# A change to a kernel

A Trainium2 kernel in raw Bass. Each change is traced through the code before it is run; then its result is given, and at the end why.

## The inputs

From the reference program:

~~~python
D_MODEL = 2048
BATCH = 1
SEQ = 256
DEPTH = 1
N_MIXERS = 3
D_FF = 4 * D_MODEL
D_PLE = 256
NORM_EPS = 1e-6
LN_EPS = 1e-5
NEG = -1e30
NSA_HEADS = 16
NSA_KV_HEADS = 4
NSA_HPG = NSA_HEADS // NSA_KV_HEADS
NSA_HEAD_DIM = D_MODEL // NSA_HEADS
NSA_CMP_LEN = 32
NSA_CMP_STRIDE = 16
NSA_CMP_HIDDEN = NSA_HEAD_DIM
NSA_SEL_LEN = 64
NSA_SEL_TOPK = 16
NSA_SEL_LOCAL = 2
NSA_WINDOW = 512
NSA_Q_BLOCK = 32
NSA_FORCE = 1e9
NSA_IN_WIDTH = NSA_HEADS * NSA_HEAD_DIM + 6 * NSA_KV_HEADS * NSA_HEAD_DIM + 3 * NSA_HEADS
CONV_WIDTH = 31
CONV_INNER = D_MODEL
GLA_HEADS = 4
GLA_DK = D_MODEL // 2 // GLA_HEADS
GLA_DV = D_MODEL // GLA_HEADS
GLA_GATE_RANK = 16
GLA_GATE_NORM = 16.0
GLA_CHUNK = 64
GLA_IN_WIDTH = 2 * GLA_HEADS * GLA_DK + 2 * GLA_HEADS * GLA_DV + GLA_GATE_RANK
N_MIXERS_2 = 4
HEAD_DIM = 64
N_HEADS = D_MODEL // HEAD_DIM
N_KV_HEADS = N_HEADS // 4
GQA_GROUP = N_HEADS // N_KV_HEADS
WINDOW = 128
Q_BLOCK = 128
DIFF_HEADS = D_MODEL // (2 * HEAD_DIM)
def setup_inputs(seed=0):
    out = dict(first_inputs(seed))
    for name, value in second_inputs(seed + 1).items():
        if name != "x":
            out[name + "_2"] = value
    return out
def setup_inputs(seed=0):
    import zlib
    import numpy as np
    out = dict(_drawn_inputs(seed))
    spreads = {}
    factors = {'norm_mix': 6.166,
     'norm_ffn': 9.225,
     'norm_ple': 200.0,
     'nsa_cmp_pos_k': 22.749,
     'nsa_cmp_pos_v': 35.265,
     'swa_sinks_2': 3.333,
     'p': 8.0,
     'ple_w_proj': 8.0,
     'ple_w_gate': 8.0}
    for name, (base, spread) in spreads.items():
        noise = np.random.default_rng([zlib.crc32(name.encode()), seed]).standard_normal(out[name].shape)
        drawn = base * np.exp(spread * noise) if base else spread * noise
        out[name] = __import__('jax').numpy.asarray(drawn.astype(out[name].dtype))
    for name, factor in factors.items():
        out[name] = (out[name] * factor).astype(out[name].dtype)
    return out
~~~

## The kernel

This version passes the check below. Parts that the changes do not touch are left out, as marked.

~~~python
from contextlib import ExitStack
import numpy as np
P = 128
S = 256
D = 2048
DT = D // P
QT = S // P
EPS = 1e-6
NEG = -1e30
HEADS, KVG, HPG = 16, 4, 4
CL, CS = 32, 16
NCMP = (S - CL) // CS + 1
# ... lines 13 to 33 left out
LEAD = 3
AHEAD = LEAD + 2
BLK = 8
# ... lines 37 to 43 left out
for _c, _n in enumerate(CHUNKS2):
    STAGES += [(f"up{_c}", 2 * _n, 16), (f"dn{_c}", 8, _n)]
PB, UB, ZB = {}, {}, {}
# ... lines 47 to 49 left out
for _name, _n, _k in STAGES:
    PB[_name], UB[_name], ZB[_name] = _p, _u, _z
# ... lines 52 to 56 left out
    _p += 1 if _name == "misc" else _blocks // BLK
    _u += _n
    _z += NZ.get(_name, _n)
NPIECE = _p
UB["end"] = _u
def columns(widths):
    at, out = 0, {}
    for name, width in widths:
        out[name] = (at, at + width)
        at += width
    return out, at
CO, NCONST = columns([("ident", P), ("mask", 2 * P), ("cmask", QT * CS), ("cvalid", QT * CS), ("sel", NB)])
# ... lines 69 to 81 stand in the diff
    for b, (j, k) in enumerate(order(n, K, mixed, **first)):
        if k == K - 1:
            at.setdefault(b // BLK, []).append(j)
    return at
# ... lines 86 to 101 left out
WO_FIRST = [(f, h) for f in range(2) for h in range(6)] + [(f, h) for f in range(2) for h in (6, 7)]
ATT_PIECES = 32 + len(WO_FIRST)
def due(at, last, step, i):
    now = [3 * g + b for g in range(3) for b in range(3) if at[step][b] is not None and 8 * g + at[step][b] == i]
    return now + [9 + b for b in range(3) if last[step][b] == i]
def swa_due(step, i):
    return due(SWA_AT, SWA_AT_LAST, step, i)
# ... lines 109 to 114 left out
class Steps:
    def __init__(self, eng, sem, base=0):
        self.eng, self.sem, self.n = eng, sem, base
    def __call__(self, ins):
        self.n = self.n + 1
        ins.then_inc(self.sem, 1)
        self.eng.wait_ge(self.sem, self.n)
def program(nc, xT, pT, wstream, consts, setup, params, grows, xrows, out):
# ... lines 123 to 126 left out
    AX = mybir.AxisListType.X
    ds = bass.ds
    bias_rows = nc.dram_tensor("bias_rows", [SWA_HEADS, RB], F32)
    with ExitStack() as ctx:
        def sb(name, shape, dt=F32):
            return ctx.enter_context(nc.sbuf_tensor(name, shape, dt))
        def sem(name):
            return ctx.enter_context(nc.semaphore(name))
# ... lines 135 to 147 left out
        bias = sb("bias", [P, 3, 4, 2 * P])
# ... lines 149 to 157 left out
        small = sb("small", [P, 6, 16])
        psum = [ctx.enter_context(nc.psum_tensor(f"bank{i}", [P, 512], F32)) for i in range(8)]
        bflat = bias[:, :, :, :].rearrange("p m a b -> p (m a b)")
# ... lines 161 to 179 left out
        yN = y[:, :, :].rearrange("p a b -> p (a b)").rearrange("p (t d) -> p t d", t=QT)
        xN = x[:, :, :].rearrange("p a b -> p (a b)").rearrange("p (t d) -> p t d", t=QT)
        gfrow, g3row = bflat[:, 4 * S:4 * S + D], bflat[:, 4 * S:4 * S + D]
# ... lines 183 to 188 stand in the diff
        gjunk = Sm[:, 4 * S:4 * S + QT * WIDE].rearrange("p (t c) -> p t c", t=QT)
        ssqA, ssqB = (nrm[:, 4 * i:4 * i + 4, :].rearrange("p a b -> p (a b)").rearrange("p (t f) -> p t f", t=QT) for i in range(2))
        nvar, nrs, nvar2, rs3c = (nrm[:, 8 + i, :] for i in range(4))
        mx, nmx, sums, esk, tot, coef = (small[:, i, :] for i in range(6))
# ... lines 193 to 205 left out
        def part(buf, t, h):
# ... lines 207 to 213 left out
        in_x = [sem(f"in_x{i}") for i in range(BLK)]
# ... lines 215 to 222 left out
        sum_ready, sum_step, var_ready, root_ready, rs_ready = (
            sem(n) for n in ("sum_ready", "sum_step", "var_ready", "root_ready", "rs_ready"))
# ... lines 225 to 232 left out
        nsa = {n: sem(f"nsa_{n}") for n in (
            "scores", "max", "step", "shift", "exp", "inverse", "scaled", "turned", "pt_act", "pt_dve", "o_done", "o_hi", "o_ready")}
        swa = {n: sem(f"swa_{n}") for n in (
            "scores", "max", "step", "shift", "sinkdiff", "exp", "sinkexp", "inverse", "scaled",
            "turned", "pt_act", "pt_dve", "o_done", "o_hi", "o_ready")}
# ... lines 238 to 250 stand in the diff
        up_c0, up_step, up_conv, up_sig, up_gated, up_h, up_hi, up_ready = (
# ... lines 252 to 258 stand in the diff
        def nsa_block(n):
            t, e0, e1 = NSA_BLOCKS[n % 3]
            return n // 3, t, e0, e1, Sm[:, n % 3 * 8 * P:(n % 3 + 1) * 8 * P].rearrange("p (e k) -> p e k", e=e1 - e0)
# ... lines 262 to 273 left out
        def swa_bias(g, e):
            m = (2 * g + e % 2) % 4
            return bias[:, m, e // 2, ::-1] if m < 3 else pAf[:, e // 2, ::-1]
# ... lines 277 to 279 left out
        def swa_out(buf, n, part):
            g, t, _, _, _ = swa_block(n)
            return buf[:, HPG * g:HPG * g + HPG, part, t * P:t * P + P]
        block = ctx.enter_context(nc.Block())
        @block.sync
        def _(sp):
# ... lines 286 to 288 left out
            for i in range(1, BLK):
# ... lines 290 to 304 left out
            for t in range(QT):
                for f in range(4):
                    sp.wait_ge(fin_out, 4 * t + f + 1)
                    w = slice(f * WIDE, f * WIDE + WIDE)
                    sp.dma_start(out[:, t, w], xN[:, t, w]).then_inc(out_done, 16)
            sp.wait_ge(out_done, 16 * 4 * QT)
# ... lines 311 to 317 stand in the diff
                    s = (p0 + q) % SLOTS
                    pe.wait_ge(lo_ready, p + (q + 1))
                    def bank(j):
                        if banks == 2:
                            return psum[(u0 + j % 2) % 4]
                        return psum[(u0 + j) % 4 + (j // 4 % 2 * 4 if banks == 8 else 0)]
                    def arrive(j, k):
                        if k == 0 and free:
                            free(j)
                        elif k == 0:
                            pe.wait_ge(z_ready, u + (j - 3 if banks == 8 and j >= 4 else j + 3 if banks == 2 and j >= 2 else j + 1))
                        if ready and j == 0:
# ... lines 330 to 343 stand in the diff
                        return last
                    if narrow:
                        for i, (j, k) in enumerate(piece):
                            arrive(j, k)
                            m = moving(j, k)
                            nc.tensor.matmul(bank(j)[:, 0:S], whi[:, s, cols(i)], m[:, 0, :], start=(k == 0), stop=False)
                            nc.tensor.matmul(bank(j)[:, 0:S], whi[:, s, cols(i)], m[:, 1, :], start=False, stop=False)
                            last = nc.tensor.matmul(bank(j)[:, 0:S], wlo[:, s, cols(i)], m[:, 0, :], start=False, stop=(k == K - 1))
# ... lines 352 to 363 stand in the diff
            def norm():
                pe.wait_ge(acc_step, BLK)
                nc.tensor.matmul(psum[4][:, 0:S], ones[:, :], acc[:, :], start=True, stop=True).then_inc(sum_ready, 1)
            def spread_rs(n):
                pe.wait_ge(diag_ready, n)
                nc.tensor.matmul(psum[4][:, 0:S], ones[:, :], acc[:, :], start=True, stop=True).then_inc(sum_ready, 1)
            def rows_group(p, p0, u, u0, K, src, ready=None, between={}, upper=False):
# ... lines 371 to 373 left out
                for k in range(K):
                    if ready:
                        pe.wait_ge(*ready(k))
                    if k % 2 == 0:
                        pe.wait_ge(lo_ready, p + (k // 2 + 1))
                    s, w = (p0 + k // 2) % SLOTS, slice(k % 2 * WIDE, k % 2 * WIDE + WIDE)
                    for t in range(QT):
                        tok = slice(t * P, t * P + P)
                        bank = psum[(u0 + t) % 4 + (4 if upper else 0)]
                        nc.tensor.matmul(bank[:, :], src[:, k, 0, tok], whi[:, s, w], start=(k == 0), stop=False)
                        nc.tensor.matmul(bank[:, :], src[:, k, 0, tok], wlo[:, s, w], start=False, stop=False)
                        last = nc.tensor.matmul(bank[:, :], src[:, k, 1, tok], whi[:, s, w], start=False, stop=(k == K - 1))
# ... lines 386 to 412 left out
            def natural(p, u, src, between={}, pitch=1, ready=None, banks=None):
                for k in range(DT):
# ... lines 415 to 419 left out
                    if ready:
                        pe.wait_ge(*ready(k))
# ... lines 422 to 520 left out
            def compress(i):
                b, l0 = divmod(i * BLK, CL)
                piece = PB["cv"] + 2 * i
                pe.wait_ge(lo_ready, piece + 1)
# ... lines 525 to 684 left out
            def out2(f):
# ... lines 686 to 701 left out
                if f == 3:
# ... lines 703 to 706 left out
                    last.then_inc(wo2_half, 1)
# ... lines 708 to 720 left out
            def half_piece(q, t, js, between=None):
# ... lines 722 to 724 left out
                for k, j in blocks:
                    if t:
                        pe.wait_ge(a4_ready, k + 1)
                    else:
                        pe.wait_ge(post_half_lo, k + 1)
                        if k == 0:
                            pe.wait_ge(z_ready, UB["up0"] + j + 1)
# ... lines 732 to 782 left out
            for c, n in enumerate(CHUNKS2):
                up, dn = f"up{c}", f"dn{c}"
                def hidden2(it, **more):
                    units(it * 8 + PB[up], PB[up], it * 4 + UB[up], UB[up], 4, DT, lambda j, k: A[:, k, :, :],
# ... lines 787 to 793 stand in the diff
                    p = it * n + f * n // 2 + PB[dn]
                    s0 = PB[dn] + f * n // 2
                    u, u0 = it * 4 + 2 * f + UB[dn], 2 * f + UB[dn]
                    for t in range(QT):
                        pe.wait_ge(z_ready, u + t + 1)
                    def rows_of(k, t):
                        s, w = (s0 + k // 2) % SLOTS, slice(k % 2 * WIDE, k % 2 * WIDE + WIDE)
                        tok = slice(t * P, t * P + P)
                        bank = psum[(u0 + t) % 4]
# ... lines 803 to 834 left out
        def _(dve):
# ... lines 836 to 840 left out
            def body(p, p0, u, u0, zu, z0, n, K, late=None, lag=1, skip=0, short=0, between={}, dst=None, direct=None, add=False,
                     hold=0, mixed=0, **first):
                at = ends(n, K, mixed, **first)
                count = n * K // BLK
                for q in range(LEAD, count + max(AHEAD, LEAD + lag)):
                    if AHEAD + skip <= q < count + AHEAD - short:
                        split_lo(p + q, (p0 + q) % SLOTS)
                    if q - LEAD - 1 in between:
                        between[q - LEAD - 1]()
                    if late:
                        for j in at.get(q - LEAD - lag - hold, []):
                            if hold == 0 or j < 4:
                                late(j)
                        for j in at.get(q - LEAD - lag, []):
                            if hold and j >= 4:
                                late(j)
                    for j in at.get(q - LEAD, []):
                        dve.wait_ge(piece_used, p + (SLOTS + q - LEAD + 1))
                        bank = psum[(u0 + j) % 4]
                        if direct:
                            direct(j).then_inc(z_ready, 1)
                            continue
                        if not dst:
                            dve.wait_ge(z_used, zu + (j + 1))
                        if add:
                            steps(V.tensor_tensor(dst(j), dst(j), bank[:, 0:S], ALU.add))
                            V.tensor_tensor(dst(j), dst(j), bank[:, S:2 * S], ALU.add).then_inc(z_ready, 1)
                            continue
                        V.tensor_reduce(dst(j) if dst else z[:, (z0 + j) % 4, :],
                                        bank[:, :].rearrange("p (h c) -> p c h", h=2), AX, ALU.add).then_inc(z_ready, 1)
            steps = Steps(dve, sum_step)
            def rsqrt(dst, var, n):
                dve.wait_ge(root_ready, n)
                steps(V.reciprocal(dst, dst))
# ... lines 875 to 880 stand in the diff
                dve.wait_ge(var_ready, n)
                return rsqrt(dst, acc[:, :], n)
# ... lines 883 to 886 left out
            def column_norm(var, ssq_of, dst, n):
                steps(V.tensor_reduce(var, ssq_of, AX, ALU.add))
                V.tensor_scalar(var, var, 1.0 / D, EPS, ALU.mult, ALU.add).then_inc(var_ready, 1)
                dve.wait_ge(var_ready, n)
                return rsqrt(dst, var, n)
# ... lines 892 to 900 left out
            def rows_body(p, p0, per, groups, evac, between={}, short=0):
                for q in range(LEAD, per * groups + AHEAD):
                    if AHEAD <= q < per * groups + AHEAD - short:
                        split_lo(p + q, (p0 + q) % SLOTS)
# ... lines 905 to 910 left out
            def tiles_lo(dst, name, f, hi_sem, ready):
                for d in range(4 * f, 4 * f + 4):
                    dve.wait_ge(hi_sem, d + 1)
                    V.scalar_tensor_tensor(dst[:, d, 1, :], psum[4 + d % 4][:, 0:S], gain(name, d), dst[:, d, 0, :].bitcast(F32),
                                           ALU.mult, ALU.subtract).then_inc(ready, 1)
# ... lines 916 to 930 left out
            nsa_step, cmp_step = Steps(dve, nsa["step"]), Steps(dve, c_step)
            def nsa_maxima(n):
# ... lines 933 to 937 left out
                for e in range(e0, e1):
                    V.tensor_tensor_reduce(probs[:, e - e0, :], nsa_score(t, e0, e), mask[:, (1 - t) * P:], 1.0, -3e38,
                                           ALU.add, ALU.max, mx[:, 8 * t + e:8 * t + e + 1]).then_inc(nsa["max"], 1)
# ... lines 941 to 983 left out
            def half_split_lo(h, ready):
                w = slice(h * WIDE, h * WIDE + WIDE)
                V.tensor_tensor(wlo[:, 0, w], raw[:, 0, w], whi[:, 0, w].bitcast(F32), ALU.subtract).then_inc(ready, 1)
# ... lines 987 to 1000 left out
            V.tensor_tensor(bflat[0:NBUCK, 1024:1024 + RB], psum[6][0:SWA_HEADS, 0:RB],
                            bflat[0:NBUCK, SO["band"][0]:SO["band"][1]], ALU.add).then_inc(table_row, 1)
# ... lines 1003 to 1010 left out
            def blocks_c(b, pos):
                dve.wait_ge(z_used, 4 + ZB["kv"] + 4 * b + 4)
                src = kvc[:, b, :, :].rearrange("p g (m s) -> p s g m", s=CS)
                for half in range(2):
                    emb = par[:, PO[pos][0] + CS * half:PO[pos][0] + CS * half + CS].unsqueeze(2).to_broadcast([P, CS, NCMP])
                    for g in range(KVG):
                        V.tensor_tensor(blkf[:, CS * half:CS * half + CS, g, :], src[:, :, g, half:half + NCMP], emb,
                                        ALU.add).then_inc(blk_step, 1)
# ... lines 1019 to 1030 left out
            for q in range(AHEAD, 15 + AHEAD):
                split_lo(p + q, (p + q) % SLOTS)
                if q in (6 + LEAD, 14 + LEAD):
                    b = (q - LEAD) // 8
                    dve.wait_ge(piece_used, SLOTS + p + 8 * b + 7)
                    V.tensor_reduce(csum[:, b, :], psum[(u + b) % 4][0:2 * NB, 0:2 * P].rearrange("p (h f) -> p f h", h=2),
                                    AX, ALU.add).then_inc(z_ready, 1)
# ... lines 1038 to 1057 left out
            V.tensor_reduce(z[0:3 * HEADS, ZB["misc"] % 4, :], psum[u % 4][0:3 * HEADS, :].rearrange("p (h c) -> p c h", h=2),
                            AX, ALU.add).then_inc(z_ready, 1)
# ... lines 1060 to 1069 left out
            def wo_in(f):
                dve.wait_ge(in_xr, 16)
                for t in range(QT):
                    w = slice(f * WIDE, f * WIDE + WIDE)
                    V.tensor_tensor(xN[:, t, w], xN[:, t, w], psum[(UB["wo"] + 2 * f + t) % 4][:, :], ALU.add).then_inc(z_ready, 1)
            p = PB["q"]
            for i in range(ATT_PIECES + 2):
# ... lines 1077 to 1092 left out
                if i < 32 and i % 2:
# ... lines 1094 to 1096 left out
                    V.tensor_reduce(z[:, (ZB["q"] + j) % 4, :], psum[(UB["q"] + j % 2) % 4][:, :].rearrange("p (h c) -> p c h", h=2),
                                    AX, ALU.add).then_inc(z_ready, 1)
# ... lines 1099 to 1114 left out
            def chunk(c, first=0):
# ... lines 1116 to 1118 left out
                def fd_in(it, f):
                    for t in range(QT):
                        dst = xN[:, t, ds((it * 2 + f) * WIDE, WIDE)]
                        V.tensor_tensor(dst, dst, psum[(UB[fd] + 2 * f + t) % 4][:, :], ALU.add).then_inc(z_ready, 1)
# ... lines 1123 to 1147 left out
            def gate_in(f):
                w = slice(f * WIDE, f * WIDE + WIDE)
                for t in range(QT):
                    dve.wait_ge(z_ready, 4 + UB["gate"] + 2 * f + t + 1)
                    steps(V.tensor_tensor(sig[:, t, :], sig[:, t, :], yN[:, t, w], ALU.mult))
                    V.tensor_tensor(yN[:, t, w], xN[:, t, w], sig[:, t, :], ALU.add).then_inc(ple_x, 1)
# ... lines 1154 to 1160 left out
            def norms_k2():
# ... lines 1162 to 1166 left out
                V.tensor_scalar(nvar2, nvar2, EPS, None, ALU.add).then_inc(var_ready, 1)
                dve.wait_ge(var_ready, 5)
# ... lines 1169 to 1176 left out
            st = Steps(dve, swa["step"])
            def swa_maxima(n):
# ... lines 1179 to 1186 left out
                for e in range(e0, e1):
                    V.tensor_tensor_reduce(probs[:, e - e0, :], swa_score(t, e0, e), swa_bias(g, e)[:, (1 - t) * P:], 1.0, -3e38,
                                           ALU.add, ALU.max, mx[:, 8 * t + e:8 * t + e + 1]).then_inc(swa["max"], 1)
# ... lines 1190 to 1194 left out
            def swa_inverse(n):
# ... lines 1196 to 1200 left out
                V.reciprocal(coef[:, c], tot[:, c]).then_inc(swa["inverse"], 1)
# ... lines 1202 to 1209 left out
            def out2_in(t, f):
                dve.wait_ge(in_g1, 16)
                dve.wait_ge(wo2_sq, 2 * f + t + 1)
# ... lines 1213 to 1215 left out
            for i in range(ATT_PIECES + 2):
# ... lines 1217 to 1224 left out
                if i + LEAD >= AHEAD:
                    split_lo(p + i + LEAD, (p + i + LEAD) % SLOTS)
                if i < 32 and i % 2:
# ... lines 1228 to 1230 left out
                    V.tensor_reduce(z[:, (ZB["q2"] + j) % 4, :], psum[(UB["q2"] + j % 2) % 4][:, :].rearrange("p (h c) -> p c h", h=2),
                                    AX, ALU.add).then_inc(z_ready, 1)
# ... lines 1233 to 1237 left out
            for i in range(13):
                if i >= 2:
                    split_lo(p + i + LEAD, (p + i + LEAD) % SLOTS)
# ... lines 1241 to 1255 stand in the diff
                w = slice(f * WIDE, f * WIDE + WIDE)
                V.scalar_tensor_tensor(xN[:, t, w], yN[:, t, w], frs[:, t:t + 1], xN[:, t, w], ALU.mult, ALU.add).then_inc(post_x, 1)
            def post_lo(d):
# ... lines 1259 to 1261 left out
            def split_next(q):
                split_lo(PB["up0"] + q, (PB["up0"] + q) % SLOTS)
# ... lines 1264 to 1270 left out
            post_add(0, 0)
# ... lines 1272 to 1276 left out
            post_add(1, 0)
            post_add(0, 1)
            for d in range(4):
                post_lo_half(d, 1)
# ... lines 1281 to 1290 stand in the diff
                steps(column_norm(xvar, xssq, xrs, 8))
                diagonal(xrs)
            def conv(i, slot):
                dve.wait_ge(up_c0, i + 1)
                w = [par[:, ds(i * 3 + (PO["conv"][0] + k), 1)] for k in range(3)]
                V.scalar_tensor_tensor(tA[:, slot, :], ub[:, slot, 1:S + 1], w[1], c0[:, slot % 2, :], ALU.mult,
                                       ALU.add).then_inc(up_step, 1)
                dve.wait_ge(up_step, i + 1)
                V.scalar_tensor_tensor(tB[:, slot, :], ub[:, slot, 2:S + 2], w[2], tA[:, slot, :], ALU.mult,
                                       ALU.add).then_inc(up_conv, 1)
            t0 = 0
            for c, n in enumerate(CHUNKS2):
                up, dn = f"up{c}", f"dn{c}"
                def hidden2(**more):
                    body(PB[up], PB[up], UB[up], UB[up], ZB[up], ZB[up], 2 * n, DT, lambda j: conv(2 * t0 + j, j % 4), **more)
                if c == 0:
                    hidden2(mixed=1, first=BY_TILE, skip=9 - AHEAD, between={0: post_norm, NORM_AT["up0"] - 1: lambda: take_rs(4, 0)})
                else:
                    hidden2()
                def down2_in(it, f):
                    for t in range(QT):
# ... lines 1312 to 1315 left out
                        else:
                            V.tensor_tensor(dst, dst, bank, ALU.add).then_inc(z_ready, 1)
                def down2(it, short=0):
                    for q in range(LEAD, n + AHEAD):
                        if AHEAD <= q < n + AHEAD - short:
# ... lines 1321 to 1329 left out
                        down2(it)
                else:
# ... lines 1332 to 1338 stand in the diff
                w = slice(3 * WIDE, 4 * WIDE)
                if t == 0:
                    dve.wait_ge(dn_half, 1)
                else:
                    dve.wait_ge(piece_used, SLOTS + NPIECE)
# ... lines 1344 to 1354 stand in the diff
                for f in range(4):
                    w = slice(f * WIDE, f * WIDE + WIDE)
                    V.scalar_tensor_tensor(xN[:, t, w], lastg[:, t, :] if f == 3 else yN[:, t, w], frs[:, c], xN[:, t, w],
                                           ALU.mult, ALU.add).then_inc(fin_out, 1)
        @block.scalar
        def _(act):
            C = nc.scalar
            def warm(function):
                C.activation(scratch[:, :], ones[:, 0:1], function)
            def split_hi(i, s, lap):
                act.wait_ge(raw_landed[s], lap)
                act.wait_ge(piece_used, i + 1)
                C.copy(whi[:, s, :], raw[:, s, :]).then_inc(hi_ready, 1)
            def split(p, p0, i, per, it):
                q = p0 + i
                split_hi(p + i, q % SLOTS, (it * (per // SLOTS) + (q // SLOTS + 1)) * 16)
            def body(p, p0, it, n, K, each=None, late=None, skip=0, short=0, between={}, hold=0, mixed=0, lag=2, **first):
                at = ends(n, K, mixed, **first)
                count = n * K // BLK
                for q in range(LEAD, count + max(AHEAD, LEAD + lag)):
                    if AHEAD + skip <= q < count + AHEAD - short:
                        split(p, p0, q, count, it)
                    if q - LEAD - 1 in between:
# ... lines 1378 to 1388 stand in the diff
                    if AHEAD <= q < pieces + AHEAD - short:
                        split(p, p0, q, pieces, it)
                    if q - LEAD in between:
                        between[q - LEAD]()
            def tiles_hi(dst, name, f, turned, hi_sem):
                for d in range(4 * f, 4 * f + 4):
                    act.wait_ge(turned, d + 1)
                    C.activation(dst[:, d, 0, :], psum[4 + d % 4][:, 0:S], ACT.Copy, scale=gain(name, d)).then_inc(hi_sem, 1)
            def squares(src, f, out_ssq, sq_sem, i0=0, per=QT):
                for t in range(QT):
                    i = i0 + per * f + t
                    if i >= 2:
                        act.wait_ge(sq_sem, i - 1)
                    C.activation(gjunk[:, t, :], src[:, t, f * WIDE:f * WIDE + WIDE], ACT.Square,
                                 accum_out=out_ssq[:, t, f:f + 1]).then_inc(sq_sem, 1)
            def load_bias(m):
                windows = bass.AP(tensor=bias_rows, offset=4 * m * RB + 1, ap=[[1, P], [RB, 4], [1, 2 * P]])
                act.dma_start(bias[:, m % 4, :, :] if m % 4 < 3 else pAf, windows).then_inc(bias_in[m % 4], 16)
            def nsa_exp(n):
                _, t, e0, e1, probs = nsa_block(n)
                act.wait_ge(nsa["shift"], n + 1)
                for e in range(e0, e1):
                    i = 8 * t + e
                    last = C.activation(probs[:, e - e0, :], probs[:, e - e0, :], ACT.Exp, bias=nmx[:, i:i + 1],
                                        accum_out=sums[:, i:i + 1])
                last.then_inc(nsa["exp"], 1)
            def nsa_copy(n):
                act.wait_ge(nsa["turned"], 2 * turn_of(n) + 1)
                C.copy(turned_to(n, 0), psum[6][:, :].rearrange("p (e q) -> p e q", e=4)).then_inc(nsa["pt_act"], 1)
            def nsa_hi(n):
                g, t, _, _, _ = nsa_block(n)
                act.wait_ge(nsa["o_done"], 2 * g + 2 - t)
                C.copy(swa_out(H, n, 0), psum[4 + t][:, :].rearrange("p (r q) -> p r q", r=HPG)).then_inc(nsa["o_hi"], 1)
            def cmp_exp(g):
                act.wait_ge(c_shift, g + 1)
                C.activation(cprob[:, :, :, :], cprob[:, :, :, :], ACT.Exp).then_inc(c_exp, 1)
            def cmp_copy(g):
                act.wait_ge(nsa["turned"], 2 * (4 * g + CMP_TURN) + 1)
                C.copy(pcT[:, 0, :, :], psum[6][0:NPAD, :].rearrange("p (r q) -> p r q", r=HPG)).then_inc(nsa["pt_act"], 1)
# ... lines 1428 to 1433 stand in the diff
            act.dma_start(bflat[0:NBUCK, 0:NSETUP], setup).then_inc(in_s, 16)
            act.wait_ge(ones_set, 1)
            warm(ACT.Square)
            act.wait_ge(in_g, 16)
            for i in range(BLK + AHEAD):
                if i < BLK:
                    act.wait_ge(in_x[i], 16)
                    for t in (2 * i, 2 * i + 1):
                        C.activation(A[:, t, 0, :], x[:, t, :], ACT.Copy, scale=gain("g_mix", t)).then_inc(x0_hi, 1)
                        if t == 0:
                            act.wait_ge(half_landed, 16)
                            C.copy(whi[:, 0, 0:WIDE], raw[:, 0, 0:WIDE]).then_inc(half_hi, 1)
                if i == 0:
                    act.wait_ge(raw_landed[0], 16)
                    C.copy(whi[:, 0, WIDE:], raw[:, 0, WIDE:]).then_inc(hi_ready, 1)
                else:
                    split(0, 0, i, 0, 0)
                for b in (2 * (i - BLK), 2 * (i - BLK) + 1) if BLK <= i < BLK + 4 else ():
                    C.activation(y[:, 2 * b:2 * b + 2, :], x[:, 2 * b:2 * b + 2, :], ACT.Square).then_inc(x0_sq, 1)
            act.wait_ge(in_c, 16)
            def project(st, it, **more):
                body(it * 8 + PB[st], PB[st], it, 4, DT, **more)
            project("kv", 0, between={NORM_AT["kv"]: lambda: root(1, rs[:, :])})
            act.wait_ge(table_row, 1)
            act.dma_start(bias_rows.ap(), bflat[0:SWA_HEADS, 1024:1024 + RB]).then_inc(rows_out, 16)
            act.wait_ge(a0_ready, DT)
            act.wait_ge(x0_sq, BLK)
            act.dma_start(x[:, :, :].rearrange("p a b -> p (a b)"), xrows).then_inc(in_xr, 16)
            def blocks_hi(b):
                act.wait_ge(blk_step, 8 * b + 8)
                C.copy(blks[:, b, :, 0, :], blkf[:, :, :, :].rearrange("p l g n -> p l (g n)")).then_inc(blk_hi, 1)
# ... lines 1465 to 1510 left out
            def hidden(c, it, **more):
                ff, _, o = chunk_at(c)
                def relu_squared(j):
                    i = c * 16 + it * 4 + j
                    act.wait_ge(z_used, c * 16 + it * 4 + (4 + ZB["ff0"] + j + 1))
                    C.activation(tA[:, j, :], zr[:, j, :], ACT.Relu).then_inc(ff_relu, 1)
                    act.wait_ge(ff_relu, i + 1)
                    C.activation(part(H, it * 4 + j, 0), tA[:, j, :], ACT.Square).then_inc(ff_hi, 1)
# ... lines 1519 to 1536 left out
            for k in range(2):
                C.copy(pA[:, k, 0, :], tC[:, k, :]).then_inc(p_hi, 1)
# ... lines 1539 to 1541 left out
            def proj_in(f):
                act.wait_ge(z_ready, 4 + UB["proj"] + 2 * f + 1)
                C.copy(yN[:, 1, f * WIDE:f * WIDE + WIDE], psum[(UB["proj"] + 2 * f + 1) % 4 + f // 2 * 4][:, :]).then_inc(z_ready, 1)
            rows_body(PB["proj"], PB["proj"], 0, 4, {f: lambda f=f: proj_in(f) for f in range(4)})
            chunk(FF_CHUNKS - 1)
            def gate_sigmoid(f):
# ... lines 1548 to 1551 left out
                for t in range(QT):
                    C.activation(sig[:, t, :], psum[(UB["gate"] + 2 * f + t) % 4][:, :], ACT.Sigmoid,
                                 scale=nrs[:, t:t + 1]).then_inc(z_ready, 1)
# ... lines 1555 to 1582 left out
            def swa_exp(n):
# ... lines 1584 to 1595 left out
                C.activation(esk[:, c], esk[:, c], ACT.Exp).then_inc(swa["sinkexp"], 1)
            def swa_copy(n):
                act.wait_ge(swa["turned"], 2 * n + 1)
                C.copy(swa_turned_to(n, 0), psum[6][:, :].rearrange("p (e q) -> p e q", e=4)).then_inc(swa["pt_act"], 1)
            def swa_hi(n):
                g, t, _, _, _ = swa_block(n)
                act.wait_ge(swa["o_done"], 2 * g + 2 - t)
                C.copy(swa_out(A, n, 0), psum[4 + t][:, :].rearrange("p (r q) -> p r q", r=HPG)).then_inc(swa["o_hi"], 1)
            def square(t, f):
                if t == 0 and f == 3:
                    act.wait_ge(wo2_half, 1)
                else:
                    act.wait_ge(piece_used, SLOTS + PB["wo2"] + (WO_FIRST.index((f, 7)) + 1 if f < 2 else 8 * f + 8))
                if f:
                    act.wait_ge(wo2_sq, 2 * f + t - 1)
                C.activation(junk[:, t, :], psum[(UB["wo2"] + 2 * f + t) % 4][:, :], ACT.Square, accum_out=ssq[:, t, f:f + 1]).then_inc(wo2_sq, 1)
            def square_x(t, f):
# ... lines 1613 to 1616 left out
                C.activation(junk[:, i % 2, :], xN[:, t, f * WIDE:f * WIDE + WIDE], ACT.Square, accum_out=xssq[:, t, f:f + 1]).then_inc(post_sq, 1)
            def post_hi_of(d):
                act.wait_ge(post_turned, d + 1)
                C.activation(A[:, d, 0, :], psum[4 + d % 4][:, 0:S], ACT.Copy, scale=gain("g2", d)).then_inc(post_hi, 1)
            warm(ACT.Exp)
            for i in range(ATT_PIECES + 2):
                if i + LEAD >= AHEAD:
# ... lines 1624 to 1638 left out
            for i in range(13):
# ... lines 1640 to 1644 left out
                if 3 <= i < 11:
                    t, w = i % QT, slice((i - 3) // QT * WIDE, (i - 3) // QT * WIDE + WIDE)
                    C.activation(xN[:, t, w], xN[:, t, w], ACT.Copy, scale=rs3c[:, t:t + 1]).then_inc(x_scaled, 1)
# ... lines 1648 to 1654 stand in the diff
                tok = slice(t * P, t * P + P)
                act.wait_ge(post_turned if t else half_turned, d + 1)
                C.activation(A[:, d, 0, tok], psum[4 + d][:, tok], ACT.Copy, scale=gain("g2", d)).then_inc(post_hi if t else post_half_hi, 1)
# ... lines 1658 to 1664 stand in the diff
                post_hi_half(d, 1)
            square_x(1, 0)
            for q in range(2, 8):
# ... lines 1668 to 1672 left out
            for c, n in enumerate(CHUNKS2):
                up, dn = f"up{c}", f"dn{c}"
                def tap(j):
                    act.wait_ge(z_used, 4 + ZB[up] + j + 1)
                    C.activation(c0[:, j % 2, :], ub[:, j % 4, 0:S], ACT.Copy,
                                 scale=par[:, ds(PO["conv"][0] + 3 * (2 * t0 + j), 1)]).then_inc(up_c0, 1)
                def tail(j):
                    if j % 2 == 0:
                        act.wait_ge(up_conv, 2 * t0 + j + 1)
                        C.activation(tC[:, j % 4, :], tB[:, j % 4, :], ACT.Sigmoid).then_inc(up_sig, 1)
                    else:
# ... lines 1684 to 1690 stand in the diff
                if n == CH:
                    with act.Fori(0, 2) as it:
                        body(it * n + PB[dn], PB[dn], it, 8, n)
                else:
                    def square3(t, f):
                        act.wait_ge(z_ready, 4 + UB[dn] + 2 * f + t + 1)
                        C.activation(zr[:, 2 * t:2 * t + 2, :].rearrange("p a b -> p (a b)"), yN[:, t, f * WIDE:f * WIDE + WIDE], ACT.Square,
                                     accum_out=ssq[:, t, f:f + 1]).then_inc(dn_sq, 1)
# ... lines 1699 to 1703 left out
                        if f and f < 4 and h == 0:
                            for t in range(QT):
                                square3(t, f - 1)
# ... lines 1707 to 1713 stand in the diff
            G = nc.gpsimd
            pool.sem_inc(z_used, 4)
            G.memset(ones[:, :], 1.0).then_inc(ones_set, 1)
# ... lines 1717 to 1721 left out
            for b in range(1, BLK):
# ... lines 1723 to 1725 left out
                G.tensor_tensor(y[:, 0:2, :], y[:, 0:2, :], y[:, 2 * b:2 * b + 2, :], ALU.add).then_inc(acc_step, 1)
            pool.wait_ge(acc_step, BLK - 1)
            G.tensor_tensor(acc[:, :], y[:, 0, :], y[:, 1, :], ALU.add).then_inc(acc_step, 1)
# ... lines 1729 to 1783 left out
            for c, n in enumerate(CHUNKS2):
                up, dn = f"up{c}", f"dn{c}"
                def preact(j):
                    take(UB[up], ZB[up], j, mul(ub[:, j % 4, 2:S + 2], rs[:, :]))
# ... lines 1788 to 1795 left out
                    G.tensor_tensor(zr[:, slot + 1, :], tC[:, slot, :], tB[:, slot + 1, :], ALU.mult).then_inc(up_h, 1)
                def product_lo(i):
                    pool.wait_ge(up_h, t0 + i + 1)
                    pool.wait_ge(up_hi, t0 + i + 1)
                    G.tensor_tensor(part(H, i, 1), zr[:, 2 * i % 4 + 1, :], part(H, i, 0).bitcast(F32), ALU.subtract).then_inc(up_ready, 1)
                for i in range(n):
                    preact(2 * i)
                    if i:
                        product_lo(i - 1)
                    preact(2 * i + 1)
                    gated(i)
                    product(i)
                product_lo(n - 1)
                t0 += n
            pool.wait_ge(in_g3, 16)
            for f in range(3):
                w = slice(f * WIDE, f * WIDE + WIDE)
                for t in range(QT):
                    pool.wait_ge(dn_sq, 2 * f + t + 1)
                    G.tensor_tensor(yN[:, t, w], yN[:, t, w], g3row[:, w], ALU.mult).then_inc(dn_pooled, 1)
def tiled(w, mixed=0, **first):
    k, n = w.shape
    tiles = w.reshape(k // P, P, n // P, P).transpose(2, 0, 1, 3)
    return ordered(tiles, mixed, **first)
def ordered(tiles, mixed, **first):
    unit, kt = zip(*order(*tiles.shape[:2], mixed, **first))
    return tiles[list(unit), list(kt)]
def kernel(**inp):
# ... lines 1824 to 1830 left out
    cut = [D + i * kvw for i in range(7)]
# ... lines 1832 to 1839 left out
    def rows_out(w):
        by_piece = rows(w).reshape(4, BLK, BLK, P, P)
        first, half = zip(*WO_FIRST)
# ... lines 1843 to 1856 left out
    up, down = a["ffn_w_up_2"][0], a["ffn_w_down_2"][0]
# ... lines 1858 to 1900 left out
~~~

## The check

Each version is built for the chip and then run in the instruction-level simulator with its race detector on. The run must end, and the outputs must be finite and agree with the reference within bounds. A version can fail by a data race, a semaphore race, a deadlock, NaN or inf, wrong values, a read of memory that it has not written, or a refusal by the build. The simulator fills memory that was never written with NaN and refuses most reads of bytes that still belong to an earlier tile.

## Change 1, to the kernel above

~~~diff
--- before.py
+++ after.py
@@ -69,13 +69,13 @@
 SO, NSETUP = columns([("onehot", RB), ("band", RB), ("table", SWA_HEADS)])
 PO, NPAR = columns([("g_mix", DT), ("g_ffn", DT), ("g_ple", DT), ("g_fin", DT), ("g0", DT), ("g1", DT), ("g2", DT),
                     ("g3", DT), ("conv", 3 * 2 * FF2_T), ("pos_k", CL), ("pos_v", CL), ("sink", SWA_HEADS)])
-BY_TILE = tuple((k, k + 1) for k in range(12)) + ((12, DT),)
+BY_TILE = tuple((k, k + 1) for k in range(12)) + ((12, 14, 0), (14, DT, 0), (12, 14, 2), (14, DT, 2))
 def order(n, K, mixed=0, first=((0, 4), (4, 8), (8, None))):
     out = []
     for g in range(0, n, 4):
         js = range(g, min(g + 4, n))
         cuts = first if g // 4 < mixed else ((0, K),)
-        out += [(j, k) for a, b in cuts for j in js for k in range(a, b or K)]
+        out += [(j, k) for a, b, *pair in cuts for j in (js[pair[0]:pair[0] + 2] if pair else js) for k in range(a, b or K)]
     return out
 def ends(n, K, mixed=0, **first):
     at = {}
@@ -183,6 +183,7 @@
         g1row = Sm[:, 0:D]
         junk = Sm[:, D:D + QT * WIDE].rearrange("p (t c) -> p t c", t=QT)
         xssq, xvar, xrs = small[:, 3, 0:8].rearrange("p (t f) -> p t f", t=QT), small[:, 4, 0:QT], small[:, 5, 0:QT]
+        pvar, hvar = small[:, 3, 8:8 + QT], small[:, 4, 8:8 + QT]
         lastg = Sm[:, 0:QT * WIDE].rearrange("p (t c) -> p t c", t=QT)
         ssq, fvar, frs = small[:, 0, 0:8].rearrange("p (t f) -> p t f", t=QT), small[:, 1, 0:QT], small[:, 2, 0:QT]
         sig = Sm[:, 0:QT * WIDE].rearrange("p (t c) -> p t c", t=QT)
@@ -238,13 +239,14 @@
         bias_in = [sem(f"bias_in{i}") for i in range(4)]
         in_xr, wo_sq, wo_turned, wo_hi, a1_ready = (sem(n) for n in ("in_xr", "wo_sq", "wo_turned", "wo_hi", "a1_ready"))
         norm_step = sem("norm_step")
+        var_most, var_half = sem("var_most"), sem("var_half")
         ff_relu, ff_hi, ff_step, ff_ready = sem("ff_relu"), sem("ff_hi"), sem("ff_step"), sem("ff_ready")
         fd_sq, fd_turned, fd_hi, a2_ready = (sem(n) for n in ("fd_sq", "fd_turned", "fd_hi", "a2_ready"))
         grs_ready, ple_x, ple_gain, ple_sq, ple_turned, ple_hi, a3_ready = (
             sem(n) for n in ("grs_ready", "ple_x", "ple_gain", "ple_sq", "ple_turned", "ple_hi", "a3_ready"))
         x_scaled = sem("x_scaled")
         in_gf, in_g1 = sem("in_gf"), sem("in_g1")
-        wo2_half, wo2_sq, post_step, post_rs = (sem(n) for n in ("wo2_half", "wo2_sq", "post_step", "post_rs"))
+        wo2_half, wo2_sq, post_rs = (sem(n) for n in ("wo2_half", "wo2_sq", "post_rs"))
         post_x, post_turned, post_hi, post_sq, a4_ready = (sem(n) for n in ("post_x", "post_turned", "post_hi", "post_sq", "a4_ready"))
         diag_ready = sem("diag_ready")
         half_turned, post_half_hi, post_half_lo = sem("half_turned"), sem("post_half_hi"), sem("post_half_lo")
@@ -252,7 +254,7 @@
             sem(n) for n in ("up_c0", "up_step", "up_conv", "up_sig", "up_gated", "up_h", "up_hi", "up_ready"))
         dn_sq, dn_scaled, in_g3 = (sem(n) for n in ("dn_sq", "dn_scaled", "in_g3"))
         dn_pooled = sem("dn_pooled")
-        fin_step, fin_rs, fin_out, out_done = (sem(n) for n in ("fin_step", "fin_rs", "fin_out", "out_done"))
+        fin_rs, fin_out, out_done = (sem(n) for n in ("fin_rs", "fin_out", "out_done"))
         dn_half = sem("dn_half")
         NORM_AT = {"kv": 3, "ff0": 4, "k2": 0, "up0": 6}
         NBLOCK = 3 * KVG
@@ -311,7 +313,7 @@
         @block.tensor
         def _(pe):
             pe.sem_inc(piece_used, SLOTS)
-            def units(p, p0, u, u0, n, K, moving, ready=None, between={}, narrow=False, banks=4, mixed=0, free=None, begin=0, **first):
+            def units(p, p0, u, u0, n, K, moving, ready=None, between={}, narrow=False, banks=4, mixed=0, free=None, begin=0, halved=(), **first):
                 blocks = order(n, K, mixed, **first)
                 for q in range(begin, len(blocks) // BLK):
                     piece = blocks[q * BLK:q * BLK + BLK]
@@ -330,14 +332,16 @@
                             pe.wait_ge(*ready(k))
                     def cols(i):
                         return slice(i * P, i * P + P)
-                    def his():
-                        for i, (j, k) in enumerate(piece):
+                    def his(part):
+                        for i in part:
+                            j, k = piece[i]
                             if his_first:
                                 arrive(j, k)
                             last = nc.tensor.matmul(bank(j)[:, :], whi[:, s, cols(i)], moving(j, k), start=(k == 0), stop=(k == K - 1))
                         return last
-                    def los():
-                        for i, (j, k) in enumerate(piece):
+                    def los(part):
+                        for i in part:
+                            j, k = piece[i]
                             if not his_first:
                                 arrive(j, k)
                             last = nc.tensor.matmul(bank(j)[:, 0:S], wlo[:, s, cols(i)], moving(j, k)[:, 0, :], start=False, stop=False)
@@ -352,12 +356,14 @@
                     else:
                         ks = [k for _, k in piece]
                         his_first = 0 in ks or (K - 1 not in ks and q % 2 == 1)
-                        if his_first:
-                            his()
-                            last = los()
-                        else:
-                            los()
-                            last = his()
+                        every = range(BLK)
+                        for part in (every[:BLK // 2], every[BLK // 2:]) if q in halved else (every,):
+                            if his_first:
+                                his(part)
+                                last = los(part)
+                            else:
+                                los(part)
+                                last = his(part)
                     last.then_inc(piece_used, 1)
                     if q in between:
                         between[q]()
@@ -787,7 +793,7 @@
                           lambda k: (a4_ready, k + 1), **more)
                 if c == 0:
                     late = {q: lambda q=q: next_tiles(q) for q in range(2, 6)}
-                    hidden2(0, mixed=1, first=BY_TILE, begin=2, between={**late, NORM_AT["up0"]: lambda: spread_rs(3)})
+                    hidden2(0, mixed=1, first=BY_TILE, begin=2, halved=(6,), between={**late, NORM_AT["up0"]: lambda: spread_rs(3)})
                 with pe.Fori(1 if c == 0 else 0, n // 2) as it:
                     hidden2(it)
                 def down2(it, f):
@@ -875,6 +881,24 @@
                 steps(V.scalar_tensor_tensor(var, var, -0.5, dst, ALU.mult, ALU.mult))
                 steps(V.tensor_tensor(var, var, dst, ALU.mult))
                 return V.scalar_tensor_tensor(dst, var, 1.5, dst, ALU.add, ALU.mult)
+            def most_of_var(sq_sem):
+                dve.wait_ge(sq_sem, 6)
+                steps(V.tensor_reduce(fvar[:, :], ssq[:, :, 0:3], AX, ALU.add))
+                V.tensor_scalar(hvar, fvar[:, :], -0.5 / D, -0.5 * EPS, ALU.mult, ALU.add).then_inc(var_most, 1)
+                for t in range(QT):
+                    V.tensor_scalar(pvar[:, t:t + 1], fvar[:, t:t + 1], 1.0 / D, EPS, ALU.mult, ALU.add).then_inc(var_ready, 1)
+            def half_var(t, sq_sem, n):
+                c = slice(t, t + 1)
+                dve.wait_ge(sq_sem, 7 + t)
+                dve.wait_ge(var_most, n)
+                V.scalar_tensor_tensor(fvar[:, c], ssq[:, t, 3:4], -0.5 / D, hvar[:, c], ALU.mult, ALU.add).then_inc(var_half, 1)
+            def rsqrt_of_half(t, n, i):
+                c = slice(t, t + 1)
+                dve.wait_ge(root_ready, n)
+                steps(V.reciprocal(frs[:, c], frs[:, c]))
+                dve.wait_ge(var_half, i)
+                steps(V.tensor_scalar(fvar[:, c], fvar[:, c], frs[:, c], frs[:, c], ALU.mult, ALU.mult))
+                return V.scalar_tensor_tensor(frs[:, c], fvar[:, c], 1.5, frs[:, c], ALU.add, ALU.mult)
             def norm(dst, n):
                 dve.wait_ge(sum_ready, n)
                 V.tensor_scalar(acc[:, :], psum[4][:, 0:S], 1.0 / D, EPS, ALU.mult, ALU.add).then_inc(var_ready, 1)
@@ -1241,15 +1265,11 @@
                 if i == 8:
                     for t in range(QT):
                         out2_in(t, 2)
-            st = Steps(dve, post_step)
+                    most_of_var(wo2_sq)
             def post_scale(t):
-                c = slice(t, t + 1)
-                dve.wait_ge(wo2_sq, 7 + t)
-                st(V.tensor_reduce(fvar[:, c], ssq[:, t, :], AX, ALU.add))
-                V.tensor_scalar(fvar[:, c], fvar[:, c], 1.0 / D, EPS, ALU.mult, ALU.add).then_inc(var_ready, 1)
+                half_var(t, wo2_sq, 1)
                 out2_in(t, 3)
-                dve.wait_ge(var_ready, 6 + t)
-                rsqrt(frs[:, c], fvar[:, c], 6 + t).then_inc(post_rs, 1)
+                rsqrt_of_half(t, 6 + t, t + 1).then_inc(post_rs, 1)
                 dve.wait_ge(post_rs, t + 1)
                 dve.wait_ge(z_ready, 4 + UB["wo2"] + 7 + t)
             def post_add(t, f):
@@ -1281,10 +1301,12 @@
             post_add(1, 1)
             for q in range(2, 8):
                 split_next(q)
+                if q == 2:
+                    post_add(0, 2)
                 for d in (2 * q, 2 * q + 1):
                     post_lo(d)
-                if q < 6:
-                    post_add(q % 2, 1 + q // 2)
+                if q < 5:
+                    post_add((q + 1) % 2, 1 + (q + 1) // 2)
             split_next(8)
             def post_norm():
                 dve.wait_ge(post_sq, 8)
@@ -1332,7 +1354,7 @@
                     for it in range(2):
                         down2(it, AHEAD * it)
                 t0 += n
-            st = Steps(dve, fin_step)
+            most_of_var(dn_sq)
             dve.wait_ge(in_g3, 16)
             for t in range(QT):
                 c = slice(t, t + 1)
@@ -1344,11 +1366,8 @@
                 V.tensor_tensor(yN[:, t, w], yN[:, t, w], psum[(UB["dn2"] + 2 + t) % 4][:, :], ALU.add).then_inc(z_ready, 1)
                 dve.wait_ge(z_ready, 4 + UB["end"] - 1 + t)
                 V.tensor_tensor(lastg[:, t, :], yN[:, t, w], g3row[:, w], ALU.mult).then_inc(dn_scaled, 1)
-                dve.wait_ge(dn_sq, 7 + t)
-                st(V.tensor_reduce(fvar[:, c], ssq[:, t, :], AX, ALU.add))
-                V.tensor_scalar(fvar[:, c], fvar[:, c], 1.0 / D, EPS, ALU.mult, ALU.add).then_inc(var_ready, 1)
-                dve.wait_ge(var_ready, 9 + t)
-                rsqrt(frs[:, c], fvar[:, c], 9 + t).then_inc(fin_rs, 1)
+                half_var(t, dn_sq, 2)
+                rsqrt_of_half(t, 9 + t, t + 3).then_inc(fin_rs, 1)
                 dve.wait_ge(fin_rs, t + 1)
                 dve.wait_ge(dn_scaled, t + 1)
                 dve.wait_ge(dn_pooled, 6)
@@ -1378,11 +1397,12 @@
                         between[q - LEAD - 1]()
                     for step, behind in ((late, lag), (each, 1)):
                         if step:
-                            for j in at.get(q - LEAD - behind - hold, []):
-                                if hold == 0 or j < 4:
+                            later = hold if step is late else 0
+                            for j in at.get(q - LEAD - behind - later, []):
+                                if later == 0 or j < 4:
                                     step(j)
                             for j in at.get(q - LEAD - behind, []):
-                                if hold and j >= 4:
+                                if later and j >= 4:
                                     step(j)
             def rows_body(p, p0, it, pieces, between={}, short=0):
                 for q in range(LEAD, pieces + AHEAD):
@@ -1428,6 +1448,10 @@
             def root(n, dst, var=acc[:, :]):
                 act.wait_ge(var_ready, n)
                 C.activation(dst, var, ACT.Sqrt).then_inc(root_ready, 1)
+            def root_of_last(t, n, sq_sem):
+                act.wait_ge(var_ready, n)
+                act.wait_ge(sq_sem, 7 + t)
+                C.activation(frs[:, t:t + 1], ssq[:, t, 3:4], ACT.Sqrt, bias=pvar[:, t:t + 1], scale=1.0 / D).then_inc(root_ready, 1)
             g0, g1 = PO["g_mix"]
             act.dma_start(par[:, g0:g1], params[:, g0:g1]).then_inc(in_g, 16)
             act.dma_start(x[:, 0:2, :], xT[:, 0:2, :]).then_inc(in_x[0], 16)
@@ -1648,7 +1672,7 @@
             warm(ACT.Sqrt)
             p = PB["up0"]
             square(0, 3)
-            root(6, frs[:, 0:1], fvar[:, 0:1])
+            root_of_last(0, 6, wo2_sq)
             for q in range(2):
                 split(p, p, q, 0, 0)
             def post_hi_half(d, t):
@@ -1658,7 +1682,7 @@
             for d in range(4):
                 post_hi_half(d, 0)
             square(1, 3)
-            root(7, frs[:, 1:2], fvar[:, 1:2])
+            root_of_last(1, 7, wo2_sq)
             split(p, p, 2, 0, 0)
             square_x(0, 0)
             for d in range(4):
@@ -1684,7 +1708,7 @@
                         act.wait_ge(up_h, t0 + j // 2 + 1)
                         C.copy(part(H, j // 2, 0), zr[:, j % 4, :]).then_inc(up_hi, 1)
                 if c == 0:
-                    body(PB[up], PB[up], 0, 2 * n, DT, tap, tail, mixed=1, first=BY_TILE, skip=9 - AHEAD,
+                    body(PB[up], PB[up], 0, 2 * n, DT, tap, tail, mixed=1, first=BY_TILE, skip=9 - AHEAD, hold=1,
                          between={0: lambda: root(8, xrs, xvar)})
                 else:
                     body(PB[up], PB[up], 0, 2 * n, DT, tap, tail)
@@ -1707,7 +1731,7 @@
                     warm(ACT.Sqrt)
                     for t in range(QT):
                         square3(t, 3)
-                        root(9 + t, frs[:, t:t + 1], fvar[:, t:t + 1])
+                        root_of_last(t, 9 + t, dn_sq)
                 t0 += n
         @block.gpsimd
         def _(pool):
~~~

### Trace

1. Hunks, in order.
- `BY_TILE`/`order`: weight-block order of the first four up0 units, pieces 6 and 7.
- `pvar`, `hvar`: `small[:,3,8:10]` and `small[:,4,8:10]`.
- Semaphores `var_most`, `var_half` in; `post_step`, `fin_step` out.
- `units`: `his(part)`, `los(part)`, `halved`; up0 passes `halved=(6,)`.
- DVE: `most_of_var`, `half_var`, `rsqrt_of_half`, the last two used in `post_scale` and the final loop.
- DVE: one `post_add` moved earlier.
- ACT `body`: `hold` now applies only to `late`; the chunk 0 up call passes `hold=1`.
- ACT: `root_of_last` replaces four `root` calls.

2. Block order. Twelve single-k cuts over four units fill blocks 0 to 47, pieces 0 to 5. Then `(12,14,0)` and `(14,DT,0)` give j0k12, j0k13, j1k12, j1k13, j0k14, j0k15, j1k14, j1k15 as piece 6. Piece 7 is the same for j2 and j3. `ends` still gives piece 6 → [0,1] and piece 7 → [2,3]. Default cuts have an empty `pair`, so they use all of `js`. The host packs through the same `order`; its call for the up weights is in left-out lines.

3. PE, q=6. `ks` holds 12 to 15, so `his_first` is False. Part one runs los and then his on k 12, 13; part two runs them on k 14, 15. Does each block arrive before use? `arrive` is called in `los` first, and the `ready` wait fires for j=0 at each k before j=1 uses that k. The stop flag falls on the k=15 his, the last write to each bank. Units 0 and 1 use different banks, so the accumulation is sound.

4. `pvar` and `hvar` overlap `esk` and `tot`. Are those still live at i==8 of the 13-trip loop? `out2_in(t, 2)` has just waited for wo2_sq 6. Squares of f=0 to 2 need matmuls over every head, hence finished attention. `xssq` and `xvar` use columns 0:8 and 0:2, so they do not meet 8:10.

5. Counts. `var_ready` stands at 5 after `norms_k2`. `most_of_var` raises it to 6 and 7, `column_norm` to 8, and the final `most_of_var` to 9 and 10. These match `root_of_last(0, 6)`, `(1, 7)`, `root(8)` and `9 + t`. `var_most` reaches 1, then 2; `var_half` reaches 1, 2, then 3, 4, matching `t + 1` and `t + 3`.

6. Arithmetic. `fvar` becomes -0.5·(sum/D + eps), because `hvar` carries -0.5·(sum of three/D + eps). Multiplying by frs twice and forming (fvar + 1.5)·frs is the same Newton step. ACT takes sqrt(ssq3/D + pvar), with a [P,1] SBUF bias, which the engine accepts. The read of `ssq[:, t, 3:4]` follows `act.wait_ge(sq_sem, 7 + t)`.

7. `half_var` overwrites `fvar` after the `pvar` instructions read it, with no direct wait on `var_ready`. Is that write ordered? DVE is strict FIFO. In the final loop, the wait on z_ready from a later DVE add also lies between. In the post stage, later `split_lo` instructions feed the wo2 matmuls, whose square raises wo2_sq to 7. The read is therefore behind the write. `hvar` and `frs` reads have `var_most` and `steps` waits.

8. `post_add` order was (0,2),(1,2),(0,3),(1,3). New: (0,2) before the `post_lo` calls of q=2, then q=2 → (1,2), q=3 → (0,3), q=4 → (1,3). The sequence and the post_x count are unchanged.

9. Final `most_of_var(dn_sq)` waits for 6. Those come from `square3(t, 0..2)`, whose z_ready increments DVE issued in `down2` beforehand. Nothing in them needs the final DVE loop.

10. ACT `body` for up0: `each=tap`, `late=tail`, lag 2, LEAD 3, `hold=1`. By hand:
- q=10: `at.get(6)` gives tap(0), tap(1).
- q=11: late looks at 11-3-2-1=5, which is empty. Each looks at 7, giving tap(2), tap(3).
- q=12: late looks at 6, giving tail(0), tail(1).
- q=13: tail(2), tail(3), then tap(4).
Before the change, q=11 ran tail(0), tail(1) first and tap(2), tap(3) after. Now tap(2) precedes tail(0) on the ACT queue.

11. What does tap(2) need? `act.wait_ge(z_used, 4 + ZB[up] + j + 1)` with j=2 is 4+ZB+3. z_used starts at 4 through `pool.sem_inc(z_used, 4)`, so this count means the third unit was consumed. The consumer is Pool's `preact(2)`, which also fills `ub[:, 2, ...]`, the data tap(2) reads.

12. Where is `preact(2)` on Pool? The loop `for i in range(n)` issues preact(0), preact(1), gated(0), product(0), and then preact(2) at i=1. The product is `G.tensor_tensor(zr[:, slot + 1, :], tC[:, slot, :], tB[:, slot + 1, :], ALU.mult)`. For chunk 0, `tC[:, 0, :]` starts from tail(0): `C.activation(tC[:, j % 4, :], tB[:, j % 4, :], ACT.Sigmoid).then_inc(up_sig, 1)`.

13. Could Pool pass product(0) without the Sigmoid? The waits of `gated` and `product` are in left-out lines. However, `up_sig` is the signal raised for that tC data, and a working kernel cannot form the gate product before the Sigmoid. Pool's program order places preact(2) behind it.

14. Can DVE break the chain? conv(0) and conv(1) proceed after tap(0) and tap(1), raising up_conv to 2. DVE never increments up_sig. DVE may also put z for units 2 and 3, but Pool cannot take them.

15. The circle is: ACT at tap(2) waits for z_used from preact(2). preact(2) is behind gated(0)/product(0) on Pool, which need up_sig from tail(0). tail(0) is behind tap(2) on ACT. Each engine blocks in its own program order, so the circle does not depend on timing.

16. A lesser question in the same place: `tap(2)` rewrites `c0[:, 0, :]`, which conv(0) reads; formerly tail(0)'s up_conv wait stood before it. The write never happens, since its z_used wait is never met, so a race there cannot come first.

17. Weighing: the norm rework, the halved piece and the moved adds all close. The `hold=1` ordering at q=11 against q=12 locks ACT and Pool on every schedule in the first up chunk. The forecast is a deadlock.

Verdict before the run: it deadlocks (chance of passing: 4 in 100).

### Result

The version deadlocked.

~~~text
DeadlockException: Deadlock detected!
simulate(): machine quiescent with 13 timeline(s) still parked — deadlock:
  Core 0: ACT waits for PL, PL waits for ACT.
  The program has branches, so an instruction said to be still to come may never run.
  Core 0: ACT is stuck at I-13777 (Activation, kernel.py:1701): z_used (Sem111) is 123 and must be >= 124. PL I-15429 (TensorTensor, kernel.py:1745) would add 1, but comes 3 instructions after I-15424, where PL is stuck; 85 more instructions would add to it.
  Core 0: PL is stuck at I-15424 (TensorTensor, kernel.py:1815): up_sig (Sem237) is 0 and must be >= 1. ACT I-13784 (Activation, kernel.py:1706) would add 1, but comes 5 instructions after I-137
~~~

## Trying a fix

Step 15 found this circle. ACT at 1701 is `tap(2)`: `z_used` 123, needed 124. PL at 1815 needs `up_sig` 1, which `tail(0)`, ACT's I-13784 at 1706, would raise. The cut message agrees. `tail(0)` must precede `tap(2)`, so `hold=1` in this call has to go.

~~~diff
--- before.py
+++ after.py
@@ -1709,5 +1709,5 @@
                         C.copy(part(H, j // 2, 0), zr[:, j % 4, :]).then_inc(up_hi, 1)
                 if c == 0:
-                    body(PB[up], PB[up], 0, 2 * n, DT, tap, tail, mixed=1, first=BY_TILE, skip=9 - AHEAD, hold=1,
+                    body(PB[up], PB[up], 0, 2 * n, DT, tap, tail, mixed=1, first=BY_TILE, skip=9 - AHEAD,
                          between={0: lambda: root(8, xrs, xvar)})
                 else:
~~~

At q=11 ACT again issues `tail(0)` and `tail(1)` before `tap(2)` and `tap(3)`, so `up_sig` can rise and Pool can reach `preact(2)`. The `up_conv` wait again guards `c0`. No count or space changes. The run had already passed the post stage with its new norm steps; the final `most_of_var(dn_sq)` and the values are still untried, though their counts close. A pass is likely. Chance of passing: 88 in 100.

The patched version passed the check.

The pass confirms that removing `hold=1` breaks the circle, and it is a cure; the patched version was not run on a chip. It gives up only the later place of `tail(0)` to `tail(3)` on ACT. The cause's "has to go" is too strong: the argument holds for Pool's printed order of `preact` calls, and moving `preact(2)` and `preact(3)` ahead of `gated(0)` is another place to work. The remaining hunks passed together; none was tested alone.

## Why change 1 failed

The rule is in-order issue with blocking waits: a step that signals another engine may not stand behind a step that waits for what that engine does only after the signal. The printed order of the code gives it. Before the change, the late lookup at q=11 was 11-3-2=6 and was served before the tap lookup 7, so `tail(0)` was ahead of `tap(2)`. A chip would hang too, since these waits cannot be met there.

The trace in hindsight. The forecast of a deadlock was right. Steps 10 to 12 and 15 decided it. Step 13 inferred the wait on `up_sig` from left-out lines; the message confirms it. Step 7 ends with its order reversed: "The read is therefore behind the write"; the `pvar` reads of `fvar` come before `half_var`'s write. Step 1 says that one `post_add` moved earlier, but all four in that loop did, as the placements in step 8 show. Step 16's doubt about `c0` closes in the code: DVE issues conv(0) and conv(1) at q=10 before it reduces units 2 and 3, which `tap(2)` and `tap(3)` need. Of the norm rework and moved adds in steps 4 to 9, the post-stage part comes before the stall in ACT's and DVE's program order and the final loop after it; the patched version keeps both and passed.

To carry over. When a change delays one step of an in-order engine behind another, list what each moved-ahead step waits for and walk the partner engine's program order up to the instruction that signals it, checking whether that instruction stands behind a wait on the delayed step.
